# A change to a kernel

A Trainium2 kernel in Tile. Each change is traced through the code before it is run; then its result is given, and at the end why.

## The inputs

From the reference program:

~~~python
D_MODEL = 1024
BATCH = 1
SEQ = 256
DEPTH = 1
HEAD_DIM = 64
HEADS_DIFF = 4
HEADS_MOBA = 8
N_HEADS_TOTAL = HEADS_DIFF + HEADS_MOBA
DIFF_WIDTH = HEADS_DIFF * 2 * HEAD_DIM
MOBA_WIDTH = HEADS_MOBA * HEAD_DIM
MIX_WIDTH = DIFF_WIDTH + MOBA_WIDTH
IN_PROJ_WIDTH = 3 * MIX_WIDTH
DIFF_Q_BLOCK = 128
MOBA_BLOCK = 256
MOBA_TOPK = 3
MOBA_Q_CHUNK = 16
NUM_BUCKETS = 32
MAX_DISTANCE = 2048
N_GROUPS = 4
EXPERTS_PER_GROUP = 8
N_EXPERTS = N_GROUPS * EXPERTS_PER_GROUP
EXPERTS_PER_TOKEN = 2
EXPERT_HIDDEN = 256
DISPATCH_CHUNK = 256
RMS_EPS = 1e-6
NEG_INF = -1e30
DEPTH_2 = 2
N_MIXERS = 2
NORM_EPS = 1e-6
D_RNN = 128 * round(4 * D_MODEL / (3 * 128))
LRU_BLOCKS = 16
LRU_BLOCK = D_RNN // LRU_BLOCKS
LRU_C = 8.0
CONV_WIDTH = 4
FOX_HEADS = 16
FOX_HEAD_DIM = D_MODEL // FOX_HEADS
QUERY_BLOCK = 128
PEER_HEADS = 8
PEER_KEYS = 128
PEER_EXPERTS = PEER_KEYS * PEER_KEYS
PEER_TOPK = 16
PEER_QDIM = 256
PEER_HALF = PEER_QDIM // 2
TOKEN_CHUNK = 128
def setup_inputs(seed=0):
    out = dict(first_inputs(seed))
    for name, value in second_inputs(seed + 1).items():
        if name != "x":
            out[name + "_2"] = value
    return out
def setup_inputs(seed=0):
    import zlib
    import numpy as np
    out = dict(_drawn_inputs(seed))
    spreads = {}
    factors = {'lambda_q1': 8.0,
     'moba_q_g': 3.332,
     'moba_k_g': 3.183,
     'l0_mix_norm_g_2': 2.948,
     'l0_lru_conv_b_2': 3.394,
     'l0_lru_ra_b_2': 8.0,
     'l0_lru_ri_b_2': 8.0,
     'l0_ffn_norm_g_2': 4.503,
     'l0_ffn_mod_b_2': 5.556,
     'l1_mix_norm_g_2': 8.0,
     'l1_mix_mod_b_2': 8.0,
     'l1_fox_f_b_2': 2.713,
     'l1_fox_q_norm_g_2': 8.0,
     'l1_fox_k_norm_g_2': 8.0,
     'l1_ffn_norm_g_2': 4.882,
     'l1_ffn_mod_b_2': 6.735}
    for name, (base, spread) in spreads.items():
        noise = np.random.default_rng([zlib.crc32(name.encode()), seed]).standard_normal(out[name].shape)
        drawn = base * np.exp(spread * noise) if base else spread * noise
        out[name] = __import__('jax').numpy.asarray(drawn.astype(out[name].dtype))
    for name, factor in factors.items():
        out[name] = (out[name] * factor).astype(out[name].dtype)
    return out
~~~

## The kernel

This version passes the check below. Parts that the changes do not touch are left out, as marked.

~~~python
import math
from contextlib import ExitStack
import concourse.bass as bass
import concourse.tile as tile
from concourse import mybir
F32 = mybir.dt.float32
F32R = mybir.dt.float32r
BF16 = mybir.dt.bfloat16
I32 = mybir.dt.int32
U32 = mybir.dt.uint32
AF = mybir.ActivationFunctionType
ALU = mybir.AluOpType
AX = mybir.AxisListType
PSUM = bass.MemoryType.PSUM
DRAM = bass.MemoryType.DRAM
P = 128
T = 256
D = 1024
EPS = 1e-6
NEG = -1e30
def view(x, offset, ap):
    return bass.AP(tensor=x.tensor, offset=x.offset + offset, ap=ap)
# ... lines 23 to 29 left out
class Kern:
    def __init__(self, ctx, tc, io):
        self.ctx, self.tc, self.nc, self.io = ctx, tc, tc.nc, io
        nc = self.nc
        self.cp = ctx.enter_context(tc.tile_pool(name="cp", bufs=1))
        self.sp = ctx.enter_context(tc.tile_pool(name="sp", bufs=2))
        self.pt = ctx.enter_context(tc.tile_pool(name="pt", bufs=2, space=PSUM))
# ... lines 37 to 41 left out
    def consts(self):
# ... lines 43 to 46 left out
        self.ident = cp.tile([P, P], F32, name="ident")
        nc.vector.tensor_scalar(self.ident, jp, 0.0, None, op0=ALU.is_equal)
# ... lines 49 to 57 left out
    def pool(self, ctx, name, bufs=1, **kw):
        return ctx.enter_context(self.tc.tile_pool(name=name, bufs=bufs, reuse_waits="tile", **kw))
    def stream(self, ctx, slots):
        self.wp = self.pool(ctx, "wp", slots)
        self.hp = self.pool(ctx, "hp")
    def raw(self, n=2048):
        return self.wp.tile([P, 2048], F32, tag="w", name="w")[:, :n]
    def load(self, src, n=2048):
        v = self.raw(n)[:src.shape[0]]
        if len(src.shape) == 3:
            v = v[:, :src.shape[1] * src.shape[2]].rearrange("p (a b) -> p a b", a=src.shape[1])
        self.nc.sync.dma_start(v, src)
        return v
# ... lines 71 to 79 left out
        for _ in self.rsqrt_steps(*a):
# ... lines 81 to 104 left out
    def norm_T(self, scale, bias=None, parts=True, h=None, ws=None):
# ... lines 106 to 122 left out
        if parts:
            hi = self.hp.tile([P, 8, T], F32R, tag="hi", name="hi")
            lo = self.hp.tile([P, 8, T], F32R, tag="lo", name="lo")
# ... lines 126 to 128 left out
            ps = self.pt.tile([P, 2, 2, P], F32, tag="tr", name="n_tr")
# ... lines 130 to 150 left out
    def col(self, src, name, n=8):
# ... lines 152 to 154 left out
class Stream:
    def __init__(self, K, srcs, ahead=3, raw=3, count=None):
        self.K, self.srcs, self.ahead, self.done, self.out = K, srcs, ahead, 0, {}
        self.raw, self.loaded, self.count = raw, [], count or 2 * len(srcs)
    def load(self, upto):
        while len(self.loaded) < min(upto, len(self.srcs)):
            src = self.srcs[len(self.loaded)]
            self.loaded.append(src(self.K) if callable(src) else self.K.load(src, 2048))
# ... lines 163 to 171 left out
    def prep(self, upto):
        while self.done < min(upto, self.count):
            j = self.done
            self.load(j // 2 + self.raw)
# ... lines 176 to 179 left out
    def first(self, n):
        self.lows = []
        for j in range(n):
            x = self.half(j)
            self.out[j] = self.parts(x)
            self.K.nc.scalar.activation(self.out[j][0], x, AF.Copy)
            self.lows.append(x)
            self.done += 1
    def low(self):
        if self.lows:
            j = self.done - len(self.lows)
            hi, lo = self.out[j]
            self.K.nc.vector.tensor_sub(lo, self.lows.pop(0), hi.bitcast(F32))
# ... lines 193 to 195 left out
def attend(K, aw, S, units):
    nc = K.nc
    def unit(halves, t, diff, finish):
        nk = P * (t + 1)
        Pr = aw.tile([P, 2, 256], F32, tag="Pr", name="Pr", bufs=3)
        sm = aw.tile([P, 2], F32, tag="sme", name="sme", bufs=3)
# ... lines 202 to 204 left out
        def biased(r):
            Sb[r] = aw.tile([P, 256], F32, tag="Sb", name="Sb", bufs=2)
            mx[r] = aw.tile([P, 1], F32, tag="mx", name="mx", bufs=4)
            nc.vector.tensor_tensor_reduce(out=Sb[r][:, :nk], in0=S[r][:, :nk], in1=halves[r][2], scale=-1.0, scalar=-NEG,
                                           op0=ALU.add, op1=ALU.min, accum_out=mx[r])
# ... lines 210 to 223 left out
        if diff is not None:
# ... lines 225 to 227 left out
            nc.vector.scalar_tensor_tensor(Pr[:, 0, :nk], Pr[:, 0, :nk], rc[:, 0:1], Pr[:, 1, :nk], op0=ALU.mult, op1=ALU.add)
        else:
            nc.scalar.activation(Pr[:, 0, :nk], Pr[:, 0, :nk], AF.Copy, scale=rc[:, 0:1])
# ... lines 231 to 233 left out
        tr = K.pt.tile([P, 2, 2, P], F32, tag="tr", name="ptr")
        for r in range(nr):
            for j in range(t + 1):
                nc.tensor.transpose(tr[:, r, j, :], Pr[:, r, j * P:(j + 1) * P], K.ident)
        yield
        PT = aw.tile([P, 2, 2, P], F32, tag="PT", name="PT", bufs=2)
        nc.scalar.activation(PT[:, :nr, :t + 1], tr[:, :nr, :t + 1], AF.Copy)
        yield
        yield from finish(PT)
    todo, live = list(units), []
# ... lines 244 to 252 left out
def steps(g, n=1):
    for _ in range(n):
# ... lines 255 to 262 left out
def finish_rows(go, done, pr, s0, s1):
# ... lines 264 to 271 left out
    for _ in pr:
        pass
def residual(K, acc, gate):
    nc = K.nc
    for t in range(2):
        for h in range(2):
            xs = K.x[t][:, h * 512:(h + 1) * 512]
            if gate is None:
                nc.vector.tensor_add(xs, acc[t][h], xs)
            else:
                g = K.raw(512)
                nc.vector.tensor_mul(g, acc[t][h], gate[:, h * 512:(h + 1) * 512])
                (nc.gpsimd if t else nc.vector).tensor_tensor(out=xs, in0=g, in1=xs, op=ALU.add)
def block1_attention(K):
    nc, io, sp, cp, tc = K.nc, K.io, K.sp, K.cp, K.tc
    with ExitStack() as ctx:
        ap_ = K.pool(ctx, "at")
        aw = K.pool(ctx, "aw", 2)
        w_in, w_out, W = io["w_in"], io["w_out"], 3072
        order = ((0, "qd", 0), (1, "kd", 1), (2, "vd", None), (3, "qm", 2), (4, "km", 3), (5, "vm", None))
        ws = Stream(K, [view(w_in, c * 512 + 4 * k4 * W, [[8 * W, P], [W, 4], [1, 512]]) for c, _, _ in order for k4 in range(2)])
        g1 = K.col(io["norm1_g"], "g1")
        ws.load(2)
# ... lines 295 to 297 left out
        for i, n in enumerate(("diff_q_g", "diff_k_g", "moba_q_g", "moba_k_g")):
            for r in range(2):
                nc.gpsimd.dma_start(gq[64 * r:64 * r + 64, i:i + 1], view(io[n], 0, [[1, 64], [1, 1]]))
        gsub = ap_.tile([P, 1], F32, name="gsub")
        nc.gpsimd.dma_start(gsub, view(io["diff_sub_g"], 0, [[1, P], [1, 1]]))
        tmp = K.raw(1024)
        lr = tmp[:1, 640:896].rearrange("p (a b) -> p a b", a=4)
        for i, n in enumerate(("lambda_q1", "lambda_q2", "lambda_k1", "lambda_k2")):
# ... lines 306 to 315 left out
        _, hi, lo, _ = K.norm_T(g1, ws=ws)
# ... lines 317 to 319 left out
        def tables():
            nc.vector.tensor_scalar(anti, ja, 0.0, None, op0=ALU.is_equal)
            ptb = K.pt.tile([P, 512], F32, tag="tr", name="ptb")
# ... lines 323 to 333 left out
            pg = K.pt.tile([P, 512], F32, tag="tr", name="pg")
# ... lines 335 to 347 left out
            nc.vector.tensor_scalar(lam1, lam1, -(0.8 - 0.6), None, op0=ALU.add)
            yield
            plam = K.pt.tile([P, 512], F32, tag="tr", name="plam")
            nc.tensor.matmul(plam[:, 0:1], K.ones[0:1, :], lam1, start=True, stop=True)
            nc.vector.tensor_copy(nlam, plam[:, 0:1])
            tb0 = [K.raw(1536).rearrange("p (a b) -> p a b", a=6) for _ in range(2)]
            for i in range(2):
                nc.sync.dma_start(tb0[i], view(gd, 6 * i * 383, [[1, P], [383, 6], [1, 256]]))
            yield
            yield
            for j in range(6):
                pf = K.pt.tile([P, 512], F32, tag="tr", name="pf")
                nc.tensor.matmul(pf, anti, tb0[j // 3][:, 2 * (j % 3):2 * (j % 3) + 2, :], start=True, stop=True)
                nc.scalar.activation(tb.rearrange("p a b -> p (a b)")[:, 512 * j:512 * j + 512], pf, AF.Copy)
# ... lines 362 to 365 left out
        def post(ps, name, gi, pool):
            if gi is None:
                nc.scalar.activation(vv[name][0], ps[0], AF.Copy)
# ... lines 369 to 383 left out
            for t in range(2):
                qn = aw.tile([P, 8, 64], F32, tag=f"qn{t}", name="qn", bufs=1)
# ... lines 386 to 389 left out
            for t in range(2):
                tr = pool.tile([P, 4, P], F32, tag="acc", name="qtr")
                for i in range(4):
                    nc.tensor.transpose(tr[:, i, :], res[t][:, 2 * i:2 * i + 2, :], K.ident)
                o = qk[name][:, :, t * P:(t + 1) * P]
                if t == 0:
                    nc.scalar.activation(o, tr, AF.Copy, scale=gq[:, gi:gi + 1])
                    yield
                else:
                    nc.vector.tensor_scalar(o, tr, gq[:, gi:gi + 1], None, op0=ALU.mult)
        def chunk(i, pool, hook):
            ps = [pool.tile([P, 512], F32, tag="acc", name="acc") for _ in range(2)]
            for j in range(4):
                w = ws.get(4 * i + j)
                for t in range(2):
                    for k in range(2):
                        kk = 2 * j + k
                        K.mm3(ps[t], (hi[:, kk, t * P:(t + 1) * P], lo[:, kk, t * P:(t + 1) * P]),
# ... lines 408 to 411 left out
        with ExitStack() as c1:
# ... lines 413 to 418 left out
            for i in range(3):
                nxt = chunk(i, acc, early)
                for g in (pend,):
                    for _ in g:
# ... lines 423 to 425 left out
        for g in (pend, tabs):
            for _ in g:
# ... lines 428 to 432 left out
        def diff_done(c, t):
            def f(PT):
                o = K.pt.tile([P, P], F32, tag="tr", name="do")
# ... lines 436 to 440 left out
                nc.scalar.activation(yd[t][:, c, :], o, AF.Copy)
# ... lines 442 to 455 left out
                tr = K.pt.tile([P, 4, P], F32, tag="tr", name="dtr")
                for i in range(4):
                    nc.tensor.transpose(tr[:, i, :], yn[:, i, :], K.ident)
                yield
                q = slice(t * P, (t + 1) * P)
                nc.scalar.activation(mhi[:, 0:4, q], tr, AF.Copy, scale=gsub)
                nc.vector.scalar_tensor_tensor(mlo[:, :, q], tr, gsub, mhi[:, 0:4, q].bitcast(F32), op0=ALU.mult, op1=ALU.subtract)
            return f
        def moba_done(c, t):
            def f(PT):
                o = K.pt.tile([P, P], F32, tag="tr", name="mo")
# ... lines 467 to 489 left out
        with ExitStack() as c2:
# ... lines 491 to 497 left out
            for i in range(3, 6):
                nxt = chunk(i, accB, late)
                for _ in pend:
# ... lines 501 to 503 left out
            for _ in pend:
                pass
            wo = Stream(K, [view(w_out, 2 * j * P * D, [[D, P], [P * D, 2], [1, D]]) for j in range(4)], ahead=2)
            wo.load(2)
# ... lines 508 to 511 left out
        finish_rows(go, done, project(K, acc, wo, mixT, 8), 28, 34)
        residual(K, acc, None)
CAP = 32
def block1_moe(K):
    nc, io, sp, tc = K.nc, K.io, K.sp, K.tc
    with ExitStack() as ctx:
        mp = ctx.enter_context(tc.tile_pool(name="mp", bufs=1, reuse_waits="tile"))
        mw = ctx.enter_context(tc.tile_pool(name="mw", bufs=2, reuse_waits="tile"))
        pm = ctx.enter_context(tc.tile_pool(name="pm", bufs=2, space=PSUM, reuse_waits="tile"))
        g2 = K.col(io["norm2_g"], "g2")
        rg = mp.tile([P, 8, 4], F32, name="rg")
        nc.scalar.dma_start(rg, view(io["router_group"], 0, [[32, P], [4, 8], [1, 4]]))
        re = mp.tile([P, 4, 8, 8], F32, name="re")
        nc.scalar.dma_start(re, view(io["router_expert"], 0, [[64, P], [8 * D, 4], [8, 8], [1, 8]]))
        iot = mp.tile([P, 256], F32, name="iot")
        nc.gpsimd.iota(iot, pattern=[[1, 256]], base=0, channel_multiplier=0, allow_small_or_imprecise_dtypes=True)
        slotp = mp.tile([P, 8], F32, name="slotp")
        nc.gpsimd.iota(slotp, pattern=[[P, 8]], base=0, channel_multiplier=1, allow_small_or_imprecise_dtypes=True)
        md = mod_steps(K, ctx, "l0_mix", [pm.tile([P, 512], F32, tag="gu", name="md") for i in range(2)], 8)
        steps(md, 3)
        h = mp.tile([P, 8, T], F32, name="h")
        _, _, _, xp = K.norm_T(g2, parts=False, h=h)
        steps(md, 2)
        rw = mp.tile([P, 8, 36], F32, name="rw")
        nc.vector.tensor_copy(rw[:, :, 0:4], rg)
        nc.vector.tensor_copy(rw[:, :, 4:].rearrange("p k (g e) -> p k g e", g=4), re.rearrange("p g k e -> p k g e"))
        xs_ = K.hp.tile([P, 2, 8, P], F32, tag="hi", name="xs")
        L = mp.tile([P, 2, 36], F32, name="L")
        Lg = mp.tile([P, 2, 8], F32, name="Lg")
# ... lines 541 to 543 left out
        pl = pm.tile([P, 512], F32, tag="sm", name="pl", bufs=1)
# ... lines 545 to 547 left out
        nc.scalar.activation(LT, pl[:36, :T], AF.Copy)
        pl = K.pt.tile([P, 2, 36], F32, tag="tr", name="plT")
        for t in range(2):
            nc.tensor.transpose(pl[:, t, :], LT[:, t * P:(t + 1) * P], K.ident[:36, :36])
# ... lines 552 to 554 left out
        gm = mp.tile([P, 2, 8], F32, name="gm")
        gi = mp.tile([P, 2, 8], U32, name="gi")
# ... lines 557 to 559 left out
        ex = mp.tile([P, 2, 4], F32, name="ex")
        nc.vector.tensor_sub(ex, L[:, :, 0:4], gm[:, :, 0:1].to_broadcast([P, 2, 4]))
        nc.scalar.activation(ex, ex, AF.Exp)
        pg = mp.tile([P, 2], F32, name="pg")
        nc.vector.reduce_sum(pg, ex, axis=AX.X)
        nc.vector.reciprocal(pg, pg)
        gf = mp.tile([P, 2], F32, name="gf")
        nc.vector.tensor_copy(gf, gi[:, :, 0])
        pen = mp.tile([P, 2, 4], F32, name="pen")
        nc.vector.tensor_tensor(out=pen, in0=iot[:, None, 0:4].to_broadcast([P, 2, 4]), in1=gf[:, :, None].to_broadcast([P, 2, 4]),
                                op=ALU.not_equal)
        nc.vector.tensor_scalar(pen, pen, NEG, None, op0=ALU.mult)
        ME = mp.tile([P, 2, 32], F32, name="ME")
        nc.vector.tensor_tensor(out=ME.rearrange("p t (g e) -> p t g e", g=4), in0=L[:, :, 4:].rearrange("p t (g e) -> p t g e", g=4),
                                in1=pen[:, :, :, None].to_broadcast([P, 2, 4, 8]), op=ALU.add)
        ev = mp.tile([P, 2, 8], F32, name="ev")
        ei = mp.tile([P, 2, 8], U32, name="ei")
        for t in range(2):
            nc.vector.max(out=ev[:, t, :], in_=ME[:, t, :])
            nc.vector.max_index(out=ei[:, t, :], in_max=ev[:, t, :], in_values=ME[:, t, :])
        ef = mp.tile([P, 2, 2], F32, name="ef")
        nc.vector.tensor_copy(ef, ei[:, :, 0:2])
        wt = mp.tile([P, 2, 2], F32, name="wt")
        e1 = mp.tile([P, 2], F32, name="e1")
        nc.vector.tensor_sub(e1, ev[:, :, 1], ev[:, :, 0])
        nc.scalar.activation(e1, e1, AF.Exp)
        den = mp.tile([P, 2], F32, name="den")
        nc.vector.tensor_scalar(den, e1, 1.0, None, op0=ALU.add)
        nc.vector.reciprocal(den, den)
        nc.vector.tensor_mul(wt[:, :, 0], den, pg)
        nc.vector.tensor_mul(wt[:, :, 1], wt[:, :, 0], e1)
        oh = mp.tile([P, 2, 2, 32], F32, name="oh")
        for t in range(2):
            for c in range(2):
                nc.vector.tensor_scalar(oh[:, t, c, :], iot[:, 0:32], ef[:, t, c:c + 1], None, op0=ALU.is_equal)
        M = mp.tile([P, 2, 32], F32, name="M")
        nc.vector.tensor_add(M, oh[:, :, 0, :], oh[:, :, 1, :])
        pp = pm.tile([P, 2, 32], F32, tag="sm", name="pp", bufs=1)
        nc.tensor.matmul(pp[:, 0, :], K.strict, M[:, 0, :], start=True, stop=True)
        nc.tensor.matmul(pp[:, 1, :], K.strict, M[:, 1, :], start=True, stop=False)
        nc.tensor.matmul(pp[:, 1, :], K.ones, M[:, 0, :], start=False, stop=True)
        pq = mp.tile([P, 2, 2, 32], F32, name="pq")
        nc.vector.tensor_tensor(out=pq, in0=oh, in1=pp[:, :, None, :].to_broadcast([P, 2, 2, 32]), op=ALU.mult)
        pos = mp.tile([P, 2, 2], F32, name="pos")
        nc.vector.reduce_sum(pos, pq, axis=AX.X)
        over = mp.tile([P, 2, 2], F32, name="over")
        nc.vector.tensor_scalar(over, pos, float(CAP), None, op0=ALU.is_ge)
        slot = mp.tile([P, 2, 2], F32, name="slot")
        nc.vector.scalar_tensor_tensor(slot, ef, float(CAP), pos, op0=ALU.mult, op1=ALU.add)
        nc.vector.scalar_tensor_tensor(slot, over, 1e6, slot, op0=ALU.mult, op1=ALU.add)
        po = pm.tile([P, 512], F32, tag="sm", name="po", bufs=1)
        nc.tensor.matmul(po[:1, :4], K.ones[:, 0:1], over, start=True, stop=True)
        nover = mp.tile([1, 1], F32, name="nover")
        nc.vector.reduce_sum(nover, po[:1, :4], axis=AX.X)
# ... lines 614 to 657 stand in the diff
        def build_oh(g):
            o = mp.tile([P, 2, 256], F32, name=f"OH{g}", tag="OH", bufs=2)
            for t in range(2):
                f = mw.tile([P, 256], F32, tag="ohf", name="ohf")
                nc.vector.tensor_scalar(f, iot, sg[:, g, t, 0:1], None, op0=ALU.is_equal)
                nc.vector.scalar_tensor_tensor(o[:, t, :], iot, sg[:, g, t, 1:2], f, op0=ALU.is_equal, op1=ALU.add)
            return o
        XG = {}
        def gather_part(g, o, k):
            if k == 0:
                XG[g] = mp.tile([P, 2, 8, P], F32, name=f"XG{g}", tag="XG", bufs=3)
            ps = pm.tile([P, 2, 256], F32, tag="y", name="gx")
            for kk in range(2):
                for t in range(2):
                    nc.tensor.matmul(ps[:, kk, :], xs_[:, t, k + kk, :], o[:, t, :], start=t == 0, stop=t == 1)
            for kk in range(2):
                dst, src, gain = XG[g][:, :, k + kk, :], ps[:, kk, :].rearrange("p (a b) -> p a b", a=2), g2[:, k + kk:k + kk + 1]
                if k % 4:
                    nc.scalar.activation(dst, src, AF.Copy, scale=gain)
                else:
                    nc.vector.tensor_scalar(dst, src, gain, None, op0=ALU.mult)
        o0 = build_oh(0)
        for k in range(0, 8, 2):
            gather_part(0, o0, k)
        SW = mp.tile([P, 2, 2, T], F32, name="SW")
        for i, src in enumerate((slot, wt)):
            ps = K.pt.tile([P, 2, 2, P], F32, tag="tr", name="swp")
            for c in range(2):
                for t in range(2):
                    nc.tensor.transpose(ps[:, c, t, :], src[:, t, c:c + 1].to_broadcast([P, P]), K.ident)
            nc.scalar.activation(SW[:, i].rearrange("p c (a b) -> p c a b", a=2), ps, AF.Copy)
        YS, CW = {}, {}
# ... lines 690 to 695 stand in the diff
            x = XG[i // 2][:, i % 2]
            gu = pm.tile([P, 512], F32, tag="gu", name="gu")
            for j, n in enumerate(("w_gate", "w_up")):
                for k in range(8):
                    for r in range(4):
                        s = r * CAP
                        nc.tensor.matmul(gu[s:s + CAP, j * 256:j * 256 + 256], x[:, k, s:s + CAP], W[n, r][:, k, :],
                                         start=k == 0, stop=k == 7, tile_position=(0, s))
            sl = mw.tile([P, 256], F32, tag="sl", name="sl")
            nc.scalar.activation(sl, gu[:, 0:256], AF.Silu)
            hid = mw.tile([P, 2, P], F32, tag="hid", name="hid")
            nc.vector.tensor_mul(hid, sl.rearrange("s (p k) -> s k p", k=2), gu[:, 256:].rearrange("s (p k) -> s k p", k=2))
            f = mw.tile([P, 2, T], F32, tag="cwf", name="cwf")
            CW[i] = mw.tile([P, T], F32, tag="cw", name="cw", bufs=4)
            nc.vector.scalar_tensor_tensor(f, SW[:, 0], slotp[:, i:i + 1], SW[:, 1], op0=ALU.is_equal, op1=ALU.mult)
            nc.vector.tensor_add(CW[i], f[:, 0, :], f[:, 1, :])
            return W, hid
        def expert_out(i, W, hid):
            ps = K.pt.tile([P, 2, P], F32, tag="tr", name="htr")
            for k in range(2):
                nc.tensor.transpose(ps[:, k, :], hid[:, k, :], K.ident)
            hT = mw.tile([P, 2, P], F32, tag="hidT", name="hidT")
            nc.scalar.activation(hT, ps, AF.Copy)
            YS[i] = XG[i // 2][:, i % 2].rearrange("p a b -> p (a b)")
            for h_ in range(2):
                y = pm.tile([P, 512], F32, tag="y", name="y")
                for k in range(2):
                    for r in range(4):
                        s = r * CAP
                        nc.tensor.matmul(y[s:s + CAP, :], hT[:, k, s:s + CAP], W["w_down", r][:, k, h_ * 512:h_ * 512 + 512],
                                         start=k == 0, stop=k == 1, tile_position=(0, s))
                if h_:
                    nc.scalar.activation(YS[i][:, 512:], y, AF.Copy)
                else:
                    nc.vector.tensor_copy(YS[i][:, :512], y)
        def combine(i):
            for t in range(2):
                for h_ in range(2):
                    ps = pm.tile([P, 512], F32, tag="sm" if h_ else "cb", name="cb", bufs=1)
# ... lines 735 to 740 stand in the diff
            if g < 3 and j == 0:
                o = build_oh(g + 1)
            cur = expert_in(i)
            if g < 3:
                for k in range(4 * j, 4 * j + 4, 2):
                    gather_part(g + 1, o, k)
            if i > 1:
                combine(i - 2)
            if prev:
                expert_out(i - 1, *prev)
            prev = cur
        combine(6)
        expert_out(7, *prev)
        combine(7)
def mod_setup(K):
    nc, io = K.nc, K.io
    K.c = K.col(io["c_2"], "c")
    nc.scalar.activation(K.c, K.c, AF.Silu)
def mod_steps(K, ctx, name, banks, ahead=2):
    nc, io = K.nc, K.io
    w, b = io[name + "_mod_w_2"], io[name + "_mod_b_2"]
    acc = K.pool(ctx, "md_" + name).tile([P, 768], F32, name="macc")
    cols = K.md[name] = K.cp.tile([P, 4, 8], F32, name="mc_" + name)
    d = K.md_rows[name] = K.dp.tile([3, D], F32, name="md_" + name)
    nc.gpsimd.dma_start(cols[:, 3, :], view(io[name + "_norm_g_2"], 0, [[8, P], [1, 8]]))
    for j in range(4):
        for o, at, n in ((0, 512 * j, 512), (512, 2 * D + 256 * j, 256)):
            nc.gpsimd.dma_start(acc[32 * j:32 * j + 32, o:o + n], view(b, at, [[0, 32], [1, n]]))
    srcs = [view(w, k * 3 * D, [[24 * D, P], [1, 2 * D]]) for k in range(8)]
    srcs += [view(w, k * 3 * D + 2 * D, [[24 * D, P], [3 * D, 2], [1, D]]) for k in range(0, 8, 2)]
    def run():
        pieces = []
        for i in range(len(srcs)):
            while len(pieces) < min(i + 1 + ahead, len(srcs)):
                pieces.append(K.load(srcs[len(pieces)]))
            v = pieces[i]
            for k in (i,) if i < 8 else (2 * i - 16, 2 * i - 15):
                n, x = (512, v) if i < 8 else (256, v[:, k % 2, :])
                for j in range(4):
                    nc.tensor.matmul(banks[i // 8][32 * j:32 * j + 32, :n], K.c[:, k:k + 1].to_broadcast([P, 32]), x[:, n * j:n * j + n],
                                     start=k == 0, stop=k == 7, tile_position=(0, 32 * j))
            if i % 8 == 7 or i == len(srcs) - 1:
                o, n, to = (0, 512, 0) if i < 8 else (512, 256, 2 * D)
                nc.vector.tensor_add(acc[:, o:o + n], banks[i // 8][:, :n], acc[:, o:o + n])
                nc.gpsimd.dma_start(view(d, to, [[n, 4], [1, n]]), acc[0:P:32, o:o + n])
            if i == 9:
                nc.gpsimd.dma_start(cols[:, 0:2, :], view(d, 0, [[8, P], [D, 2], [1, 8]]))
                nc.gpsimd.tensor_tensor(out=cols[:, 2, :], in0=cols[:, 1, :], in1=cols[:, 3, :], op=ALU.mult)
                nc.gpsimd.tensor_tensor(out=cols[:, 2, :], in0=cols[:, 2, :], in1=cols[:, 3, :], op=ALU.add)
# ... lines 790 to 794 left out
def gate_rows(K, name, gate):
    K.nc.sync.dma_start(gate, view(K.md_rows[name], 2 * D, [[0, P], [1, D]]))
    return gate
RN, LB, NB = 1408, 88, 16
AH, SL = 3, 9
ORDER = tuple((k, "xxxxgggggg"[:i].count(k)) for i, k in enumerate("xxxxgggggg"))
EARLY = 5
LK = 96
def lru(K):
    nc, io, sp, tc = K.nc, K.io, K.sp, K.tc
    with ExitStack() as ctx:
# ... lines 806 to 808 left out
        W = 2 * RN
        CH = 4 * LB
        pieces = {"x": lambda n: [view(io["l0_lru_in_w_2"], n * CH + 4 * k4 * W, [[8 * W, P], [W, 4], [1, CH]]) for k4 in range(2)],
                  "g": lambda n: [view(io["l0_lru_in_w_2"], RN + 256 * n, [[8 * W, P], [W, 8], [1, min(256, RN - 256 * n)]])]}
# ... lines 813 to 817 left out
        ws.load(2)
        sA, sB = mod_cols(K, "l0_mix")
        prm = lp.tile([P, LB], F32, name="prm")
        nc.gpsimd.dma_start(prm[0:64, :], view(io["l0_lru_conv_w_2"], 0, [[LB, 64], [1, LB]]))
        for i, n in enumerate(("conv_b", "ra_b", "ri_b", "lambda")):
            nc.gpsimd.dma_start(prm[64 + 16 * i:80 + 16 * i, :], view(io[f"l0_lru_{n}_2"], 0, [[LB, 16], [1, LB]]))
        gw = lp.tile([LK, 2, NB, LB], F32, name="gw")
        xcs = [lp.tile([LK, 4, T], F32, name=f"xc{i}") for i in range(2)]
        _, hi, lo, _ = K.norm_T(sA, sB, ws=ws)
# ... lines 827 to 829 left out
        for i, n in enumerate(("ra_w", "ri_w")):
            nc.gpsimd.dma_start(gw[:LB, i], view(io[f"l0_lru_{n}_2"], 0, [[LB, LB], [LB * LB, NB], [1, LB]]))
# ... lines 832 to 834 left out
        def params():
            pp = K.pt.tile([P, P], F32, tag="tr", name="prt")
            nc.tensor.transpose(pp[:LB, :], prm, K.ident)
# ... lines 838 to 846 left out
            nc.vector.scalar_tensor_tensor(la, e[:, 1], -4.0, e[:, 0], op0=ALU.mult, op1=ALU.add)
# ... lines 848 to 853 left out
        def chunk(i, pool, hooks):
            ps = [pool.tile([P, CH], F32, tag="acc", name="lacc", bufs=4) for _ in range(2)]
            for j in range(4):
                w = ws.get(first["x", i] + j)
                for k in range(2):
                    for t in range(2):
                        kk = 2 * j + k
                        K.mm3(ps[t], (hi[:, kk, t * P:(t + 1) * P], lo[:, kk, t * P:(t + 1) * P]),
# ... lines 862 to 864 left out
            nc.scalar.activation(rows[:, 0], ps[0], AF.Copy)
            nc.vector.tensor_copy(rows[:, 1], ps[1])
            return rows
        def chunk_T(i, pool, hooks):
            n = min(2, RN // P - 2 * i)
            ps = pool.tile([P, 2, T], F32, tag="acc", name="gacc", bufs=2 if acc else 4)
            for m in range(n):
                w = ws.get(first["g", i] + m)
                for k in range(8):
                    K.mm3(ps[:, m, :], [z[:, k, :] for z in w], (hi[:, k, :], lo[:, k, :]), k == 0, k == 7)
# ... lines 875 to 878 left out
        def turn(rows, half):
            tr = K.pt.tile([LB, 2, 2, P], F32, tag="tr", name="ltr")
            for b in range(2):
                for t in range(2):
                    nc.tensor.transpose(tr[:, b, t, :], rows[:, t, (2 * half + b) * LB:(2 * half + b + 1) * LB], K.ident)
            return tr.rearrange("p b t q -> p b (t q)")
        def post_x(rows, c):
# ... lines 886 to 888 left out
            for half in range(4):
                if half >= 2:
                    for s in range(1, 4):
                        for b in range(2):
                            m = 2 * (half - 2) + b
                            wi = (3 - s) * 16 + 4 * c + m
                            nc.vector.scalar_tensor_tensor(xc[:LB, m, s:], trs[half - 2][:, b, :T - s], pc[:, wi:wi + 1], xc[:LB, m, s:], op0=ALU.mult, op1=ALU.add)
# ... lines 896 to 906 left out
            for half in range(3):
                for b in (2 * half - 2, 2 * half - 1):
                    if b >= 0:
                        n = 4 * c + b
                        for i, dst in enumerate((rt, it)):
                            nc.scalar.activation(dst[:, b, :], gs[b][:, i, :], AF.Tanh, bias=hb[:, i, n:n + 1], scale=0.5)
                for b in (2 * half, 2 * half + 1):
                    if b < 4:
                        g = lg[0].tile([LB, 2, T], F32, tag="tr", name="lg")
# ... lines 916 to 919 left out
            nc.vector.scalar_tensor_tensor(rt, rt, 1.0, la[:, q, None].to_broadcast([LB, 4, T]), op0=ALU.add, op1=ALU.mult)
            nc.vector.scalar_tensor_tensor(it, it, 1.0, xc[:LB], op0=ALU.add, op1=ALU.mult)
# ... lines 922 to 926 left out
            a2 = lw.tile([LB, 4, T], F32, tag="a2", name="a2", bufs=1)
            nc.vector.tensor_mul(a2, rt, rt)
            nc.vector.scalar_tensor_tensor(th, a2, 1.0, th, op0=ALU.add, op1=ALU.mult)
# ... lines 930 to 936 left out
            nc.vector.tensor_tensor_scan(f(hc), f(rt), f(th), 0.0, op0=ALU.mult, op1=ALU.add)
# ... lines 938 to 944 left out
            for _ in range(1):
                yield
            rows_in[0] += 4 * LB
        def post_g(ps, i):
            n = ps.shape[1]
            y = lw.tile([P, 2, T], F32, tag="gel", name="gel", bufs=3)[:, :n]
# ... lines 951 to 956 left out
            h, l = (lw.tile([P, 2, T], F32R, tag="y" + r, name="y" + r, bufs=3)[:, :n] for r in ("hi", "lo"))
            nc.scalar.activation(h, y, AF.Copy)
# ... lines 959 to 963 left out
        def out(n=1):
            while acc and n and outs[0] in ready:
                k = outs[0]
                h, l = ready.pop(k)
                w = wo.get(k)
# ... lines 969 to 975 left out
        def last_rows(K):
            v = K.raw().rearrange("p (a b) -> p a b", a=2)
            nc.sync.dma_start(v[:, 0, :], view(w, 10 * P * D, [[D, P], [1, D]]))
            return v
        wo = Stream(K, [view(w, 2 * j * P * D, [[D, P], [P * D, 2], [1, D]]) for j in range(5)] + [last_rows], ahead=2, raw=2,
                    count=RN // P)
        hooks = [params()]
        with ExitStack() as c1:
            pl = K.pool(c1, "pl", space=PSUM)
            lg.append(K.pt)
            hooks.append(mod_steps(K, ctx, "l0_ffn", [pl.tile([P, 512], F32, name=f"md{i}") for i in range(2)]))
            for i, (kind, n) in enumerate(ORDER[:EARLY]):
# ... lines 988 to 1003 left out
def log1p(K, out, e, s, t):
    nc = K.nc
    nc.vector.tensor_scalar(t, e, 2.0, None, op0=ALU.add)
# ... lines 1007 to 1009 left out
    nc.vector.tensor_scalar(out, t, 2.0 / 15, 2.0 / 13, op0=ALU.mult, op1=ALU.add)
    for n in (11, 9, 7, 5, 3, 1):
        nc.vector.tensor_mul(out, out, t)
        nc.vector.tensor_scalar(out, out, 2.0 / n, None, op0=ALU.add)
    nc.vector.tensor_mul(out, out, s)
def fox(K):
    nc, io, sp, tc = K.nc, K.io, K.sp, K.tc
    W = 4 * D + 16
    H, E = 16, 64
    with ExitStack() as ctx:
# ... lines 1020 to 1024 left out
        ws = Stream(K, [view(w_in, c * 512 + 4 * k4 * W + (16 if c > 5 else 0), [[8 * W, P], [W, 4], [1, 512]])
                        for c in order for k4 in range(2)])
        ws.load(2)
        sA, sB = mod_cols(K, "l1_mix")
        wf = fp.tile([P, 8, 16], F32, name="wf")
        nc.gpsimd.dma_start(wf, view(w_in, 3 * D, [[8 * W, P], [W, 8], [1, 16]]))
        fb = fp.tile([16, 1], F32, name="fb")
        nc.gpsimd.dma_start(fb, view(io["l1_fox_f_b_2"], 0, [[1, 16], [1, 1]]))
        gn = fp.tile([66, 2], F32, name="gn")
        nc.gpsimd.memset(gn, 1.0)
        for i, n in enumerate(("q", "k")):
            nc.gpsimd.dma_start(gn[0:64, i:i + 1], view(io[f"l1_fox_{n}_norm_g_2"], 0, [[1, 64], [1, 1]]))
        mask = fp.tile([P, 256], F32, name="mask")
        mi = aw.tile([P, 256], I32, tag="Sb", name="mi", bufs=2)
        nc.gpsimd.iota(mi, pattern=[[1, 256]], base=-128, channel_multiplier=-1)
        _, hi, lo, _ = K.norm_T(sA, sB, ws=ws)
        cum = fp.tile([P, 2, 2, 16], F32, name="cum")
        def forget():
# ... lines 1043 to 1048 left out
            ps = K.pt.tile([P, 512], F32, tag="tr", name="fps")
            for k in range(8):
                K.mm3(ps[:16, :T], (whi[:, k, :], wlo[:, k, :]), (hi[:, k, :], lo[:, k, :]), k == 0, k == 7)
# ... lines 1052 to 1054 left out
            pz = K.pt.tile([P, 512], F32, tag="tr", name="pz")
            for t in range(2):
                nc.tensor.transpose(pz[:, 16 * t:16 * t + 16], zT[:, t * P:(t + 1) * P], K.ident[:16, :16])
# ... lines 1058 to 1068 left out
            pc = K.pt.tile([P, 512], F32, tag="tr", name="pc")
# ... lines 1070 to 1080 left out
        def chunk(i, pool, hook):
            ps = [pool.tile([P, 512], F32, tag="acc", name="facc") for _ in range(2)]
            for j in range(4):
                w = ws.get(4 * i + j)
                for k in range(2):
                    for t in range(2):
                        kk = 2 * j + k
                        K.mm3(ps[t], (hi[:, kk, t * P:(t + 1) * P], lo[:, kk, t * P:(t + 1) * P]),
# ... lines 1089 to 1091 left out
        def chunk_T(i, pool, hook):
            ps = [pool.tile([P, 2, T], F32, tag="acc", name="foacc") for _ in range(2)]
            wt = []
            for j in range(4):
                wt.append(ws.get(4 * i + j))
            for m in range(4):
                for k in range(8):
                    w = wt[k // 2]
                    c = slice(m * P, (m + 1) * P)
                    K.mm3(ps[m // 2][:, m % 2, :], (w[0][:, k % 2, c], w[1][:, k % 2, c]), (hi[:, k, :], lo[:, k, :]), k == 0, k == 7)
                hook(m)
            return ps
        def post_qk(ps, half, qi, pool):
# ... lines 1105 to 1117 left out
            for t in range(2):
                qn = aw.tile([P, 8, 66], F32, tag=f"qn{t}", name="fqn", bufs=1)
# ... lines 1120 to 1125 left out
            for t in range(2):
                for g in range(2):
                    tr = pool.tile([66, 4, P], F32, tag="acc", name="fqtr")
                    for i in range(4):
                        nc.tensor.transpose(tr[:, i, :], res[t][:, 4 * g + i, :], K.ident)
                    o = qT[qi][:, 8 * half + 4 * g:8 * half + 4 * g + 4, t * P:(t + 1) * P]
                    if g == 0:
                        nc.scalar.activation(o, tr, AF.Copy, scale=gn[:, qi:qi + 1])
                    else:
                        nc.vector.tensor_scalar(o, tr, gn[:, qi:qi + 1], None, op0=ALU.mult)
                if t == 0:
                    yield
        def post_v(ps, half):
            nc.scalar.activation(v[0][:, half * 512:half * 512 + 512], ps[0], AF.Copy)
# ... lines 1140 to 1145 left out
        def segment(half, pool, hook):
            pend = iter(())
            for i in range(4):
# ... lines 1149 to 1152 left out
                for _ in pend:
# ... lines 1154 to 1157 left out
            for _ in pend:
                pass
        def finish(c, t):
            def f(PT):
                o = K.pt.tile([P, P], F32, tag="tr", name="fmo")
# ... lines 1163 to 1168 left out
                y = aw.tile([P, P], F32, tag="fy", name="fy", bufs=2)
                nc.vector.scalar_tensor_tensor(y, sig[:, c, q], 1.0, o, op0=ALU.add, op1=ALU.mult)
                yield
                yh, yl = oT(c, q)
                nc.scalar.activation(yh, y, AF.Copy, scale=0.5)
# ... lines 1174 to 1201 left out
        wo = Stream(K, [view(w, 2 * j * P * D, [[D, P], [P * D, 2], [1, D]]) for j in range(4)], ahead=2)
# ... lines 1203 to 1213 left out
def peer(K, L):
    nc, io, sp, tc = K.nc, K.io, K.sp, K.tc
    pre = f"l{L}_peer_"
    with ExitStack() as ctx:
# ... lines 1218 to 1222 left out
        R = ExitStack()
        rp = K.pool(R, "rp")
        fw = K.pool(R, "pw", 2)
# ... lines 1226 to 1261 left out
            ps = K.pt.tile([P, 4, P], F32, tag="tr", name="n_tr")
# ... lines 1263 to 1291 left out
            ps = K.pt.tile([P, 2, T], F32, tag="tr", name="pq")
# ... lines 1293 to 1312 left out
        ps = K.pt.tile([P, 2, T], F32, tag="tr", name="pq")
# ... lines 1314 to 1474 left out
            ps = K.pt.tile([P, 3, P], F32, tag="tr", name="eTp")
# ... lines 1476 to 1576 left out
        wt = K.pool(ctx, "wt")
# ... lines 1578 to 1601 left out
            ps = K.pt.tile([P, 4, P], F32, tag="tr", name="wps")
# ... lines 1603 to 1613 left out
        flow, turn_ = [], [0]
# ... lines 1615 to 1645 left out
        def load(e):
            if e < P:
                rows_[e] = gp.tile([P, D], F32, tag="g", name="vr")
                nc.sync.dma_start(rows_[e], view(io[pre + "v_2"], e * P * D, [[D, P], [1, D]]))
        his, ws = {}, {}
        def vparts(e):
            if e < P and e not in his:
                his[e] = vp.tile([P, D], F32R, tag="vh", name="vh", bufs=3)
                lo = gp.tile([P, D], F32R, tag="g", name="vl")
# ... lines 1655 to 1699 left out
        for _ in range(5):
# ... lines 1701 to 1724 left out
    io = {}
    for name, a in zip(_INS, args):
        io[name] = a[0] if len(a.shape) > 1 and a.shape[0] == 1 and name != "c_2" else a
    out = args[len(_INS)][0]
    K = Kern(ctx, tc, io)
# ... lines 1730 to 1766 left out
    for i, (shape, dtype) in enumerate(_OUTS):
# ... lines 1768 to 1773 left out
~~~

## The check

Each version is built for the chip and then run in the instruction-level simulator with its race detector on. The run must end, and the outputs must be finite and agree with the reference within bounds. A version can fail by a data race, a semaphore race, a deadlock, NaN or inf, wrong values, a read of memory that it has not written, or a refusal by the build. The simulator fills memory that was never written with NaN and refuses most reads of bytes that still belong to an earlier tile. Tile gives a tile its slot at its first write; tiles of one tag take their slots in the order in which the code first writes them, while other ready work may be reordered; a deadlock over slots is found when the kernel is built.

## Change 1, to the kernel above

~~~diff
--- before.py
+++ after.py
@@ -614,44 +614,6 @@
         nov = mp.tile([1, 1], I32, name="nov")
         nc.vector.tensor_copy(nov, nover)
         steps(md, 4)
-        def load(src):
-            w = mp.tile([P, 2, 8, P], F32, name="fw", tag="XG", bufs=3).rearrange("p a b c -> p (a b c)")
-            w = w.rearrange("p (a b) -> p a b", a=src.shape[1])
-            nc.sync.dma_start(w, src)
-            return w
-        n = nc.values_load(nov, min_val=0, max_val=512)
-        with tc.If(n > 0):
-            wo = mp.tile([P, 2, 2], F32, name="wo")
-            nc.vector.tensor_mul(wo, wt, over)
-            WO = mp.tile([P, 2, 32], F32, name="WO")
-            for t in range(2):
-                nc.vector.tensor_scalar(WO[:, t], oh[:, t, 0, :], wo[:, t, 0:1], None, op0=ALU.mult)
-                nc.vector.scalar_tensor_tensor(WO[:, t], oh[:, t, 1, :], wo[:, t, 1:2], WO[:, t], op0=ALU.mult, op1=ALU.add)
-            for e in range(32):
-                W = [load(view(io[m], e * D * 256, [[2048, P], [256, 8], [1, 256]])) for m in ("w_gate", "w_up")]
-                wd = load(view(io["w_down"], e * D * 256, [[2048, P], [D, 2], [1, D]]))
-                for t in range(2):
-                    gu = pm.tile([P, 512], F32, tag="gu", name="fgu")
-                    for j in range(2):
-                        for k in range(8):
-                            nc.tensor.matmul(gu[:, j * 256:j * 256 + 256], h[:, k, t * P:(t + 1) * P], W[j][:, k, :],
-                                             start=k == 0, stop=k == 7)
-                    sl = mw.tile([P, 256], F32, tag="sl", name="fsl")
-                    nc.scalar.activation(sl, gu[:, 0:256], AF.Silu)
-                    nc.vector.tensor_scalar(sl, sl, WO[:, t, e:e + 1], None, op0=ALU.mult)
-                    hid = mw.tile([P, 2, P], F32, tag="hid", name="fhid")
-                    nc.vector.tensor_mul(hid, sl.rearrange("s (p k) -> s k p", k=2), gu[:, 256:].rearrange("s (p k) -> s k p", k=2))
-                    ps = K.pt.tile([P, 2, P], F32, tag="tr", name="fhtr")
-                    for k in range(2):
-                        nc.tensor.transpose(ps[:, k, :], hid[:, k, :], K.ident)
-                    hT = mw.tile([P, 2, P], F32, tag="hidT", name="fhidT")
-                    nc.scalar.activation(hT, ps, AF.Copy)
-                    for q in range(2):
-                        y = pm.tile([P, 512], F32, tag="y", name="fy")
-                        for k in range(2):
-                            nc.tensor.matmul(y, hT[:, k, :], wd[:, k, q * 512:q * 512 + 512], start=k == 0, stop=k == 1)
-                        xs = K.x[t][:, q * 512:q * 512 + 512]
-                        nc.vector.tensor_add(xs, y, xs)
         sg = mp.tile([P, 4, 2, 2], F32, name="sg")
         for g in range(4):
             nc.vector.tensor_scalar(sg[:, g], slot, -256.0 * g, None, op0=ALU.add)
@@ -690,6 +652,8 @@
         def expert_in(i):
             W = {}
             for n in ("w_gate", "w_up", "w_down"):
+                if i == 2 and n == "w_down":
+                    general()
                 for r in range(4):
                     e = (4 * i + r) * D * 256
                     W[n, r] = K.load(view(io[n], e, [[2048, P], [D, 2], [1, D]] if n == "w_down" else [[2048, P], [256, 8], [1, 256]]), 2048)
@@ -735,6 +699,46 @@
                     nc.tensor.matmul(ps, CW[i][:, t * P:(t + 1) * P], YS[i][:, h_ * 512:h_ * 512 + 512], start=True, stop=True)
                     xs = K.x[t][:, h_ * 512:h_ * 512 + 512]
                     nc.vector.tensor_add(xs, ps, xs)
+        def load(src):
+            w = K.hp.tile([P, 2048], F32, name="fw", tag="lo").rearrange("p (a b) -> p a b", a=src.shape[1])
+            nc.sync.dma_start(w, src)
+            return w
+        def general():
+            n = nc.values_load(nov, min_val=0, max_val=512)
+            with tc.If(n > 0):
+                wo = mp.tile([P, 2, 2], F32, name="wo")
+                nc.vector.tensor_mul(wo, wt, over)
+                WO = mp.tile([P, 2, 32], F32, name="WO")
+                for t in range(2):
+                    nc.vector.tensor_scalar(WO[:, t], oh[:, t, 0, :], wo[:, t, 0:1], None, op0=ALU.mult)
+                    nc.vector.scalar_tensor_tensor(WO[:, t], oh[:, t, 1, :], wo[:, t, 1:2], WO[:, t], op0=ALU.mult, op1=ALU.add)
+                for e in range(32):
+                    gus = [pm.tile([P, 512], F32, tag="gu", name="fgu") for _ in range(2)]
+                    for j, m in enumerate(("w_gate", "w_up")):
+                        w = load(view(io[m], e * D * 256, [[2048, P], [256, 8], [1, 256]]))
+                        for t in range(2):
+                            for k in range(8):
+                                nc.tensor.matmul(gus[t][:, j * 256:j * 256 + 256], h[:, k, t * P:(t + 1) * P], w[:, k, :],
+                                                 start=k == 0, stop=k == 7)
+                    wd = load(view(io["w_down"], e * D * 256, [[2048, P], [D, 2], [1, D]]))
+                    for t in range(2):
+                        gu = gus[t]
+                        sl = mw.tile([P, 256], F32, tag="sl", name="fsl")
+                        nc.scalar.activation(sl, gu[:, 0:256], AF.Silu)
+                        nc.vector.tensor_scalar(sl, sl, WO[:, t, e:e + 1], None, op0=ALU.mult)
+                        hid = mw.tile([P, 2, P], F32, tag="hid", name="fhid")
+                        nc.vector.tensor_mul(hid, sl.rearrange("s (p k) -> s k p", k=2), gu[:, 256:].rearrange("s (p k) -> s k p", k=2))
+                        ps = K.pt.tile([P, 2, P], F32, tag="tr", name="fhtr")
+                        for k in range(2):
+                            nc.tensor.transpose(ps[:, k, :], hid[:, k, :], K.ident)
+                        hT = mw.tile([P, 2, P], F32, tag="hidT", name="fhidT")
+                        nc.scalar.activation(hT, ps, AF.Copy)
+                        for q in range(2):
+                            y = pm.tile([P, 512], F32, tag="y", name="fy")
+                            for k in range(2):
+                                nc.tensor.matmul(y, hT[:, k, :], wd[:, k, q * 512:q * 512 + 512], start=k == 0, stop=k == 1)
+                            xs = K.x[t][:, q * 512:q * 512 + 512]
+                            nc.vector.tensor_add(xs, y, xs)
         prev, o = None, None
         for i in range(8):
             g, j = divmod(i, 2)
~~~

### Trace

1. Hunks in order.
   - Hunk 1 removes the old `load` (tag "XG", 3 slots) and the `tc.If(n > 0)` block, which stood after `steps(md, 4)`. `nover` and `nov` stay.
   - Hunk 2, in `expert_in`, calls `general()` once: at i == 2, after the eight gate/up loads and before the four w_down loads.
   - Hunk 3 adds `load` on `K.hp` tag "lo" with shape [128, 2048] F32, and `general()`, which does `values_load` and `tc.If`. Each expert now holds two "gu" banks and loads gate, up and down one after another. It also uses "sl", "hid", "hidT", "y", "tr" and `K.x`.

2. Do the names resolve? `general` is a local of `block1_moe`, bound before the loop `for i in range(8)` and called only inside it, so the closure cell is filled at the call. Its `n`, `w`, `e`, `j` and `gus` are its own locals. `expert_in`'s `n` is the string of that function's loop, so `values_load` does not overwrite it. The outer `n` that was removed has no reader in the lines printed after it. `h`, `oh`, `wt`, `over` and `nov` are outer variables. Later code uses `h_` for its loops, so `h` stays the tile.

3. Do the moved reads still see the right bytes? `h`, `oh`, `wt`, `over` and `nov` are `mp` tiles with names of their own and no shared tag, and the printed code between the old and new places writes none of them. `SW` only reads `slot` and `wt`. `sg` only reads `slot`. The values are unchanged at i == 2.

4. The "lo" slot. [P, 8, T] in F32R is 8·256·4 = 8192 bytes per partition, and [P, 2048] in F32 is 8192 as well, so the tag does not widen. In this block `norm_T(g2, parts=False, h=h)` skips the `if parts:` allocation, and `xs_` holds "hi", not "lo". The earlier owner is the attention's `lo`, whose readers precede. Where `stream` is called is left out, so whether "lo" already has room in this `hp` is not shown; at worst it adds 8 KiB.

5. One slot for three loads. For expert 0, gate goes in, then 2·8 = 16 matmuls read it. Up is another tile of the tag and waits for gate's release, and 16 matmuls read it. `wd` then waits for up's release, and eight matmuls (t, q, k) read it. Expert 1's gate waits for those, and expert 31 goes the same way. No reader of an earlier weight stands after the next load, so one slot makes no cycle. The shapes rearrange: a=8 gives 8·256 and a=2 gives 2·1024, both 2048.

6. PSUM "gu", two slots. Both `fgu` are open through gate and up. Who else holds "gu" at i == 2? The banks of `md` came first, and experts 0 and 1 each took one, released by their Silu and `tensor_mul`; expert 2's own `gu` is requested after the call. Both slots can therefore come free. The next pair waits for Silu and `tensor_mul` of the previous pair, which need only `wd` later, so there is no cycle.

7. Accumulation flags. In bank t the gate group finishes k == 7 on columns 0:256 before up's k == 0 on 256:512. The start clears the bank's written-bits, not its data, as the Trainium skill's PSUM page states; the gate sum has no further accumulating matmul. Interleaving t=0 and t=1 uses different banks. The sums stay whole.

8. The live tile across the call. At i == 2, `prev` is expert 1's (W, hid), and `expert_out(1)` reads that `hid` only after `expert_in(2)` returns. The tag "hid" has two slots. Does `fhid` run out? Expert 0's `hid` was read by `expert_out(0)` at i == 1, so one slot is free. `fhid` for t=0 takes it and its two transposes release it. The t=1 tile needs a slot: slots come from a free pool, so the same slot serves again, 64 times in all. A strict rotation would ask for expert 1's slot and stall, but allocation at first write from free slots does not. The live `hid` is not overwritten.

9. Other tags at i == 2. "y": the `gx` tiles of group 1 and `expert_out(0)`'s y were all read before. "tr": `htr` of expert 0 is copied out. "hidT": expert 0's was read by its down matmuls. "sl": read by expert 1's `tensor_mul`. "cw" holds CW[0] and CW[1], which `general` does not touch. "XG" is now used only for gathered tokens and the expert outputs written over them, so removing the fallback loads takes nothing away.

10. Weight slots "w". Before the call, expert 1's four w_down tiles still await `expert_out(1)`, and eight gate/up tiles of expert 2 are written: 12 tiles. Could the If hold up a load that only later work can free? With 12 or more slots all are placed before it. With fewer, some of the up loads wait on expert 2's gate matmuls, which do not depend on the If. The slot count of `wp` stands in left-out lines, and nothing inside `general` asks for a "w" slot. The remaining risk is an If that acts as a scheduling wall with a small `wp`; no printed line shows that.

11. `K.x`. The old order was fallback, then combine(0..7). The new one is fallback at i == 2 inside `expert_in`, with `combine(0)` after it in the same trip. Both add to the same `xs` views on VectorE, and Tile tracks those accesses. The inputs of `xs_` and `h` were taken from `K.x` before. The terms are the same and only the place moves.

12. Operand rules. `tensor_add(xs, y, xs)` has one PSUM input; `tensor_mul` for `hid` has `sl` in SBUF and `gu` in PSUM. The load goes through sync into SBUF. The weights moved from tag "XG" to "lo" keep dtype F32, so the matmul operands match those of the removed code.

13. Weighing. No certain fault was found. The riskiest new access is `fhid` taking "hid" slots while expert 1's `hid` waits, closed by expert 0's release in `expert_out(0)` and reuse of the free slot. After it come the twelve "w" tiles before the If, where a build deadlock is possible but unsupported. The forecast is that the version should pass, with deadlock as the main alternative.

Verdict before the run: it passes the check (chance of passing: 72 in 100).

### Result

The version deadlocked.

~~~text
DeadlockException: Deadlock detected!
Tile fhid_2270 (needed by I-2219, BassTileConditionalBlock from kernel.py::708) is waiting for a slot of tag 'hid' of pool 'mw' (bufs=2); only 1 of that tag's slots is held (by hid_2137), but this control-flow block can't start until as many are free as its body uses.
If the tiles on a line above must be live at the same time, raise bufs= for their tag or give some of them another tag.
  line 1774, in kernel: with _tile.TileContext(nc) as tc, ExitStack() as ctx:
~~~

## Trying a fix

`fhid_2270` cannot enter the conditional block: tag 'hid' of pool 'mw' has bufs=2, and `hid_2137` holds one slot. The block needs as many free slots at its start as its body uses, so reuse of one free slot, as step 8 assumed, does not suffice. The held tile is expert 1's `hid`: `general()` runs in `expert_in(2)`, while `expert_out(1)` comes after it. That reader's `htr` follows `fhtr` in tag "tr", so it cannot go ahead of the block either. The call inserted at `i == 2` sets this off; the old place had no live `hid`. `fhid` needs a tag with no owner living across the call. "ohf" fits: [P, 256] F32, also 1024 bytes, two slots, last read in `build_oh`, before the call. A third 'hid' slot might be claimed by the body too.

~~~diff
--- before.py
+++ after.py
@@ -727,5 +727,5 @@
                         nc.scalar.activation(sl, gu[:, 0:256], AF.Silu)
                         nc.vector.tensor_scalar(sl, sl, WO[:, t, e:e + 1], None, op0=ALU.mult)
-                        hid = mw.tile([P, 2, P], F32, tag="hid", name="fhid")
+                        hid = mw.tile([P, 2, P], F32, tag="ohf", name="fhid")
                         nc.vector.tensor_mul(hid, sl.rearrange("s (p k) -> s k p", k=2), gu[:, 256:].rearrange("s (p k) -> s k p", k=2))
                         ps = K.pt.tile([P, 2, P], F32, tag="tr", name="fhtr")
~~~

The block no longer asks for 'hid'. Both "ohf" slots come free once `build_oh(2)` has run, and the next request is `build_oh(3)`, after the block. The tag does not widen, so no space is added. "gu", "sl", "hidT", "y" and "tr" have no earlier owner whose reader stands after the call. The risk left is a second wait behind this one: the unprinted slot count of `wp`, or the "lo" slot. Chance of passing: 82 in 100.

The patched version passed the check.

The run confirms that the block gets its slots once `fhid` leaves tag "hid", and that no second deadlock stood behind the first; it was not run on a chip. Whether the inputs of the check made `n > 0`, so that the block's body was executed, is not printed. For the check the patch cures the fault, and the change is kept whole. What it gives up: the block now shares "ohf" with `build_oh`, so it waits for the reads in `build_oh(2)`, and `build_oh(3)` waits for it.

## Why change 1 failed

The rule comes from the builder's message: a conditional block takes its slots as a whole, so for each tag the slots that its body uses must be free, or already held by tiles that the body uses, when it starts, however often one slot could serve inside. Before the change the block stood ahead of every `expert_in`, so no expert's `hid` was live and both slots were free.

On a chip. The build stops while the instructions are being ordered, so no program exists and nothing reaches a chip.

The trace in hindsight. Step 8 went wrong. It saw the exact place, expert 1's `hid` live across the call, then closed it with "slots come from a free pool, so the same slot serves again, 64 times in all". That assumed a conditional block can start while fewer slots are free than its body uses, as straight-line code can. With `general()` called before `expert_out(i - 1, *prev)` and two slots of "hid", the printed lines already showed one slot held and a body using two.

Step 10 did ask whether the If could act as a scheduling wall, but only for the "w" tiles, where the body asks for none; the same question on "hid" would have found the fault. Step 10 is also wrong that expert 2's gate matmuls "do not depend on the If": they write expert 2's `gu`, whose first write in tag "gu" comes after those of the block's `fgu` tiles. Step 13 repeated step 8's closure as its ground for passing. Step 9 holds: for "y", "tr", "hidT" and "sl", tags that the body also uses, the last reader of every earlier tile is written before the call. The patched version leaves those four tags as they were, and it passed.

To carry over. When a `tc.If` block is put at a place where tiles are live, count for each tag of its body the slots the body uses and the slots held by other tiles, which the body does not use and whose last readers cannot go ahead of the block; the two must fit `bufs` together.
